# A change to a kernel

A Trainium2 kernel in raw Bass. Each change is traced through the code before it is run; then its result is given, and at the end why.

## The inputs

From the reference program:

~~~python
D_MODEL = 1024
BATCH = 1
SEQ = 256
DEPTH = 1
MEM_LEN = 256
HEAD_DIM = 64
N_HEADS = D_MODEL // HEAD_DIM
N_KV_GROUPS = 4
HEADS_PER_GROUP = N_HEADS // N_KV_GROUPS
CMP_BLOCK = 32
CMP_STRIDE = 16
SEL_BLOCK = 64
SEL_TOP_N = 16
WINDOW = 512
Q_BLOCK = 128
SEL_Q_CHUNK = 16
CONV_CH = D_MODEL
CONV_WIDTH = 31
X_HEADS = 4
X_HEAD_DIM = D_MODEL // X_HEADS
D_FF = int(math.ceil(8 * D_MODEL / 3 / 256)) * 256
REL_BUCKETS = 32
REL_MAX_DIST = 128
EPS = 1e-6
SPLIT_SIZES = (
    2 * CONV_CH,
    N_HEADS * HEAD_DIM,
    N_KV_GROUPS * HEAD_DIM,
    N_KV_GROUPS * HEAD_DIM,
    N_KV_GROUPS * HEAD_DIM,
    N_KV_GROUPS * HEAD_DIM,
    N_KV_GROUPS * HEAD_DIM,
    N_KV_GROUPS * HEAD_DIM,
    3 * N_HEADS,
    D_MODEL,
    D_MODEL,
)
N_IN = sum(SPLIT_SIZES)
SPLIT_POINTS = tuple(int(v) for v in np.cumsum(SPLIT_SIZES)[:-1])
D_MIX = D_MODEL
D_A = D_MIX // 2
D_B = D_MIX - D_A
A_GROUPS = 8
A_GROUP_DIM = D_A // A_GROUPS
CHUNK = 128
B_HEADS = 8
N_KEYS = 128
def setup_inputs(seed=0):
    out = dict(first_inputs(seed))
    for name, value in second_inputs(seed + 1).items():
        if name != "x":
            out[name + "_2"] = value
    return out
def setup_inputs(seed=0):
    import zlib
    import numpy as np
    out = dict(_drawn_inputs(seed))
    spreads = {}
    factors = {'norm_mix_g': 3.104,
     'conv_ln_g': 2.726,
     'norm_x_g': 6.649,
     'ln_v_g_2': 10.55,
     'ln_v_b_2': 9.861,
     'b_spatial_2': 10.412,
     'out_norm_a_g_2': 10.774,
     'out_norm_b_g_2': 10.305,
     'norm2_g_2': 9.936,
     'final_norm_g_2': 8.178,
     'conv_dw_b': 3.234,
     'conv_ln_b': 4.726,
     'norm_ffn_g': 4.305}
    for name, (base, spread) in spreads.items():
        noise = np.random.default_rng([zlib.crc32(name.encode()), seed]).standard_normal(out[name].shape)
        drawn = base * np.exp(spread * noise) if base else spread * noise
        out[name] = __import__('jax').numpy.asarray(drawn.astype(out[name].dtype))
    for name, factor in factors.items():
        out[name] = (out[name] * factor).astype(out[name].dtype)
    return out
~~~

## The kernel

This version passes the check below. Parts that the changes do not touch are left out, as marked.

~~~python
from contextlib import ExitStack
import math
import numpy as np
import concourse.bass as bass
from concourse import mybir
F32 = mybir.dt.float32
F32R = mybir.dt.float32r
U32 = mybir.dt.uint32
ALU = mybir.AluOpType
ACT = mybir.ActivationFunctionType
AX = mybir.AxisListType.X
P = 128
S = 256
TT = S // P
D = 1024
KC = D // P
RING = 4
# ... lines 18 to 20 left out
G, R, HD = 4, 4, 64
NH = G * R
CONV_W = 31
CMP_BLOCK, CMP_STRIDE = 32, 16
NCMP = (S - CMP_BLOCK) // CMP_STRIDE + 1
XH, XHD = 4, 256
FC = 22
# ... lines 28 to 37 stand in the diff
    UNITS += _n
(G_MIX, G_X, G_FFN, G_FINAL, G_NORM1, G_NORM2, CONV_B, CONV_LNG, CONV_LNB, G_OUT2) = range(10)
def build(nc, stream, xT_d, memT_d, cols_d, dw_d, onehot_d, relb_d, pos_d, w1_d, w2_d, ident_d, iota_d,
          lnv_d, rope_d, wsT_d, bs_d, lc_d, skT_d, fg_d, out_d):
    ctx = ExitStack()
    with ctx:
        def sb(name, shape, dt=F32):
            return ctx.enter_context(nc.sbuf_tensor(name, shape, dt))
        def sem(name):
            return ctx.enter_context(nc.semaphore(name))
# ... lines 48 to 52 left out
        h_hi = sb("hidden_hi", [P, 2, S], F32R)
        h_lo = sb("hidden_lo", [P, 2, S], F32R)
        arena = sb("arena", [P, P * S])
        ident = sb("ident", [P, P])
# ... lines 57 to 60 left out
        routeT = sb("routeT", [P, 3, S])
        hot = sb("onehots", [P, 2, 2, 2, P])
# ... lines 63 to 66 left out
        def at(offset, *dims):
            n = int(np.prod(dims))
            v = arena[:, offset:offset + n]
            if len(dims) == 2:
                v = v.rearrange("p (a b) -> p a b", a=dims[0])
            elif len(dims) == 3:
                v = v.rearrange("p (a b c) -> p a b c", a=dims[0], b=dims[1])
            elif len(dims) == 4:
                v = v.rearrange("p (a b c d) -> p a b c d", a=dims[0], b=dims[1], c=dims[2])
            return v
        xT = at(0, KC, S)
# ... lines 78 to 113 left out
        stat = at(13448, 32)
        qk2T = at(13824, 2, 4, S)
        lc = at(15872, TT, S)
        mix = at(16384, 2, TT, 512)
        tmpA = at(18432, TT, 512)
# ... lines 119 to 141 stand in the diff
        fsq = at(2048, TT, D)
        fg = at(4096, D)
        bank = [ctx.enter_context(nc.psum_tensor(f"bank{b}", [P, 512], F32)) for b in range(8)]
        bias_d = nc.dram_tensor("bias_rows", [NH, P, 512], F32, kind="Internal")
# ... lines 146 to 148 left out
        unit_done = sem("unit_done")
        bank_free = [sem(f"bank_free{b}") for b in range(8)]
        act_seq, dve_seq, pool_seq = sem("act_seq"), sem("dve_seq"), sem("pool_seq")
        consts_in, const2_in, lnv_in = sem("consts_in"), sem("const2_in"), sem("lnv_in")
# ... lines 153 to 203 left out
        sk_s = sem("sk_s")
        routed = sem("routed")
        route_t = sem("route_t")
        c_exp = sem("c_exp")
# ... lines 208 to 213 stand in the diff
        fin_copy = sem("fin_copy")
        fin_out = sem("fin_out")
        fg_in = sem("fg_in")
        stored = sem("stored")
        U = FIRST
        (O_MIX, O_MEM, O_CONV, O_Y, O_X, O_XO, O_FFN, O_2, O_MIX2, O_PEER) = range(10)
        FIRST_USE = [U[n] for n in ("uconv", "xk", "pw", "wout", "xq", "xo", "ffn", "ua", "wout2", "wq2")]
        FROM_PSUM = (O_XO, O_MIX2)
        READY = [KC * (k + 1 - sum(f < k for f in FROM_PSUM)) for k in range(10)]
        uses, filled, base = [0] * 8, {}, {}
        def emptied(eng, name):
            b, n = filled[name]
            eng.wait_ge(bank_free[b], n)
        block = ctx.enter_context(nc.Block())
        @block.sync
        def _(sp):
            def load(u, slot, guarded):
                if guarded:
                    sp.wait_ge(lo_ready, u - RING + 1)
                src = stream[u] if isinstance(u, int) else stream[bass.ds(u, 1)].rearrange("a p n -> p (a n)")
# ... lines 234 to 247 left out
        def _(pe):
            def take(b, name=None):
                if uses[b]:
                    pe.wait_ge(bank_free[b], uses[b])
                uses[b] += 1
                if name is not None:
                    filled[name] = (b, uses[b])
            def drained(*banks):
                for b in banks:
                    pe.wait_ge(bank_free[b], uses[b])
# ... lines 258 to 263 left out
            def project_cols(u, b, name=None):
                s = u % RING
                unit(u)
                take(b, name)
                for c in range(KC):
                    c0 = slice(c * P, (c + 1) * P)
                    m = three(bank[b][:, 0:S], w_hi[:, s, c0], w_lo[:, s, c0], a_hi[:, c, :], a_lo[:, c, :],
                              c == 0, c == KC - 1)
                m.then_inc(unit_done, 1)
            def project_rows(u0, b, name):
                for t in range(TT):
                    take(b + t, (name, t))
                for j in range(4):
                    s = (u0 + j) % RING
                    unit(u0 + j)
                    for k in range(2):
                        c = 2 * j + k
                        n0 = slice(k * 512, (k + 1) * 512)
# ... lines 282 to 287 left out
                    m.then_inc(unit_done, 1)
            def operand(k):
                if k in FROM_PSUM:
                    drained(4, 5, 6, 7)
                else:
                    pe.wait_ge(opnd_ready, READY[k])
# ... lines 294 to 305 left out
            cj = 0
# ... lines 307 to 313 left out
            for t in range(TT):
                t0 = slice(t * P, (t + 1) * P)
                take(2 + t, ("gates", t))
                for c in range(KC):
                    n0 = slice(c * P, c * P + 3 * NH)
# ... lines 319 to 322 left out
            m.then_inc(unit_done, 1)
# ... lines 324 to 335 left out
            drained(0)
            take(2, "kcmp")
            pe.matmul(bank[2][:, 0:2 * NCMP], w2[:, 0, :], cmid[:, 0, :], start=True, stop=True).then_inc(cmp_o, 1)
            drained(1)
# ... lines 340 to 428 left out
            for h in range(XH):
# ... lines 430 to 439 left out
                drained(2 + s)
# ... lines 441 to 454 left out
            for b in range(4):
                take(b, ("ffn", b))
                for k in range(2):
                    pe.matmul(bank[b][:, k * S:(k + 1) * S], ident[:], xT[:, 2 * b + k, :], start=k == 0, stop=False,
                              skip_group_check=True)
            operand(O_FFN)
            def ffn_up(u, slot, b, free):
# ... lines 462 to 468 left out
                m.then_inc(unit_done, 1)
            def ffn_down(u, slot, f, par, last=False):
# ... lines 471 to 476 left out
                m.then_inc(unit_done, 1)
            u0 = U["ffn"]
# ... lines 479 to 502 left out
            pe.wait_ge(const2_in, 64)
# ... lines 504 to 519 left out
            drained(0, 1, 6, 7)
# ... lines 521 to 528 left out
            for h in range(H2):
# ... lines 530 to 534 left out
                for kt in range(2):
                    for t in range(TT):
                        m = pe.transpose(bank[2 + s][:, kt * S + t * P:kt * S + (t + 1) * P],
                                         prob2[:, s, t * S + kt * P:t * S + (kt + 1) * P], ident[:])
                m.then_inc(p2t, 1)
                drained(2 + s)
                take(4 + s, ("o2", h))
# ... lines 542 to 547 left out
            for c in range(KC):
                b = 4 + cj % 4
                cj += 1
                take(b, ("mixT", c))
                for t in range(TT):
                    m = pe.transpose(bank[b][:, t * P:(t + 1) * P], mix[:, c // 4, t, (c % 4) * P:(c % 4 + 1) * P], ident[:])
                m.then_inc(mix_t, 1)
            operand(O_MIX2)
            for n in range(8):
# ... lines 557 to 609 stand in the diff
                for c in range(KC):
                    c0 = slice(c * P, (c + 1) * P)
# ... lines 612 to 617 stand in the diff
                for t in range(TT):
                    t0 = slice(t * P, (t + 1) * P)
                    for half in range(2):
                        n0 = slice(half * 512, (half + 1) * 512)
                        o = bank[2 * t + half][:, :]
                        pe.matmul(o, h_hi[:, par, t0], w_hi[:, slot, n0], start=False, stop=False, skip_group_check=True)
# ... lines 624 to 644 stand in the diff
            pool.dma_start(ident[:], ident_d).then_inc(consts_in, 16)
            pool.dma_start(cols[:], cols_d).then_inc(consts_in, 16)
            pool.dma_start(onehot[0:32], onehot_d).then_inc(onehot_in, 16)
            pool.dma_start(relb[0:32], relb_d).then_inc(onehot_in, 16)
# ... lines 649 to 655 left out
            for kv in range(2):
                for half in range(2):
                    r = slice(half * HD, (half + 1) * HD)
# ... lines 659 to 661 left out
            emptied(pool, "brow")
# ... lines 663 to 668 left out
            for h in range(NH):
                pool.dma_start(bias[:, h, :], bass.AP(bias_d, h * P * 512 + P - 1, [[511, P], [1, 384]])).then_inc(bias_in, 16)
            for hh in range(NH):
# ... lines 672 to 674 left out
                for b in range(3):
                    for t in range(TT):
                        n0, n1 = [(0, P), (P, 384)][t] if b < 2 else (t * NCMP, (t + 1) * NCMP)
                        v = prob[:, s, 384 * b + n0:384 * b + n1]
                        ins = pool.tensor_scalar(v, v, rinv[:, s, 2 * b + t:2 * b + t + 1], 1.0, ALU.mult, ALU.mult)
                ins.then_inc(scaled, 1)
            for h in range(XH):
                pool.wait_ge(xs_rinv, h + 1)
                emptied(pool, ("xs", h))
                for t in range(TT):
                    v = xprob[:, h % 2, t * S:(t + 1) * S]
                    ins = pool.tensor_scalar(v, v, rinv[:, h % 2, t:t + 1], 1.0, ALU.mult, ALU.mult)
                ins.then_inc(xs_scaled, 1)
            pool.wait_ge(norm_sum, 3)
            for dst, src in ((wsT, wsT_d), (rope, rope_d), (bs, bs_d), (lc, lc_d)):
                pool.dma_start(dst, src).then_inc(const2_in, 16)
# ... lines 691 to 693 left out
            pool.dma_start(skT, skT_d).then_inc(const2_in, 16)
            pool.dma_start(iota, iota_d).then_inc(const2_in, 16)
# ... lines 696 to 698 left out
        def _(act):
            rounded, seq = [0], [0]
            def hi(u, slot):
                act.wait_ge(landed[slot], (u - slot) * (16 // RING) + 16)
                if not isinstance(u, int) or u >= RING:
                    act.wait_ge(unit_done, u - RING + 1)
                act.activation(w_hi[:, slot, :], raw[:, slot, :], ACT.Copy).then_inc(hi_ready, 1)
            def hi_to(n):
                for u in range(rounded[0], min(n, UNITS)):
                    hi(u, u % RING)
                rounded[0] = max(rounded[0], n)
            def after(ins):
                ins.then_inc(act_seq, 1)
                seq[0] += 1
                act.wait_ge(act_seq, seq[0])
            def from_unit(u):
                hi_to(u + RING)
                act.wait_ge(unit_done, u + 1)
            def copy_cols(name, n, dst, scale=1.0, func=ACT.Copy):
                from_unit(U[name] + n)
                b, _ = filled[(name, n)]
                act.activation(dst, bank[b][:, 0:S], func, scale=scale).then_inc(bank_free[b], 1)
            def copy_rows(name, first, dst, scale=1.0, func=ACT.Copy):
                from_unit(first + 3)
                for t in range(TT):
                    b, _ = filled[(name, t)]
# ... lines 725 to 730 left out
            def operand(k, source, ready, first=0, scale=None):
                hi_to(FIRST_USE[k] + RING - 1)
                act.wait_ge(unit_done, FIRST_USE[k]) if FIRST_USE[k] else None
                for c in range(KC):
                    ready(c)
                    act.activation(a_hi[:, c, :], source(c), ACT.Copy, scale=1.0 if scale is None else scale(c))\
                       .then_inc(opnd_hi, 1)
            def normed_operand(k, n):
                operand(k, lambda c: hf[:, c, :], lambda c: act.wait_ge(norm_out, KC * n + c + 1))
# ... lines 740 to 744 left out
            act.activation(brow[0:NH, 0:S], bank[2][0:NH, 0:S], ACT.Copy).then_inc(bank_free[2], 1)
# ... lines 746 to 749 left out
            for j in range(KC):
# ... lines 751 to 753 left out
                b, _ = filled[("uconv", 2 * j + 1)]
# ... lines 755 to 782 left out
            def nsa_exp(hh):
                s = hh % 2
                act.wait_ge(biased, hh + 1)
                for b in range(3):
                    for t in range(TT):
# ... lines 788 to 790 left out
                        ins = act.activation(v, v, ACT.Exp, bias=mx[:, s, k:k + 1], accum_out=sums[:, s, k:k + 1])
                ins.then_inc(exped, 1)
            nsa_exp(0)
            nsa_exp(1)
            for hh in range(NH):
# ... lines 796 to 798 left out
                act.activation(pT[:, hh % 2, 0, :], bank[2][:, 0:384], ACT.Copy).then_inc(bank_free[2], 1)
# ... lines 800 to 806 left out
            operand(O_CONV, lambda c: sq[:, c, :], lambda c: act.wait_ge(conv_act, c + 1))
            hi_to(U["wout"] + RING - 1)
            operand(O_Y, lambda c: hf[:, c, :], lambda c: act.wait_ge(y_ready, c + 1))
# ... lines 810 to 814 left out
            def x_exp(h):
# ... lines 816 to 819 left out
                for t in range(TT):
                    ins = act.activation(xprob[:, s, t * S:(t + 1) * S], bank[s][:, t * S:(t + 1) * S], ACT.Exp,
                                         bias=mx[:, s, t:t + 1], accum_out=sums[:, s, t:t + 1])
                ins.then_inc(bank_free[s], 1)
            hi_to(U["xo"] + RING - 1)
            x_exp(0)
            for h in range(XH):
# ... lines 827 to 832 left out
                act.activation(xpT[:, s, :], bank[2 + s][:, :], ACT.Copy).then_inc(bank_free[2 + s], 1)
                for k in range(2):
                    c = 2 * h + k
                    act.wait_ge(xo_done, c + 1)
                    b, _ = filled[("xo_in", c)]
                    act.activation(a_hi[:, c, :], bank[b][:, 0:S], ACT.Copy).then_inc(opnd_hi, 1)
# ... lines 839 to 841 left out
            u0 = U["ffn"]
            def ffn_act(u, k, par, f, n):
                b = 4 + 2 * par
                act.wait_ge(unit_done, u + 1)
                if f is not None:
                    act.wait_ge(hid_ready, f)
                act.activation(act2[:, par, :], bank[b][:, 0:S], ACT.Silu).then_inc(bank_free[b], 1)
            def ffn_hi(par, n, k):
                act.wait_ge(bank_free[5 + 2 * par], n)
                act.activation(h_hi[:, par, :], act2[:, par, :], ACT.Copy).then_inc(hid_hi, 1)
            n0 = base["ffn"]
# ... lines 853 to 856 left out
            with act.Fori(0, 5) as i:
                for k in range(4):
                    u, par = u0 + 2 + 3 * k, (k + 1) % 2
# ... lines 860 to 881 left out
            for n in range(2):
                for half in range(2):
                    act.wait_ge(qk_t, 2 * n + half + 1)
                    act.activation(qk2T[:, n, 2 * half:2 * half + 2, :].rearrange("p a b -> p (a b)"), bank[6 + half][:, :],
                                   ACT.Copy).then_inc(bank_free[6 + half], 1)
            def exp2(h):
                s = h % 2
                act.wait_ge(s2_biased, h + 1)
                for t in range(TT):
                    v = prob2[:, s, t * S:(t + 1) * S]
                    ins = act.activation(v, v, ACT.Exp, bias=mx[:, s, t:t + 1], accum_out=sums[:, s, t:t + 1])
                ins.then_inc(s2_exp, 1)
            exp2(0)
            for h in range(H2):
# ... lines 896 to 901 left out
                act.activation(pT2[:, s, :], bank[2 + s][:, :], ACT.Copy).then_inc(bank_free[2 + s], 1)
            row_std(stat[:, 4:8], TT + 1)
            for c in range(KC):
                act.wait_ge(mix_t, c + 1)
                b, _ = filled[("mixT", c)]
                act.activation(a_hi[:, c, :], bank[b][:, 0:S], ACT.Copy, scale=cols[:, G_OUT2, c:c + 1]).then_inc(opnd_hi, 1)
# ... lines 908 to 932 stand in the diff
                act.wait_ge(unit_done, u + 1)
                if n is not None:
                    act.wait_ge(ehid_ready, n)
                act.activation(act2[:, par, :], bank[4 + par][:, 0:S], ACT.Gelu_apprx_tanh).then_inc(bank_free[4 + par], 1)
# ... lines 937 to 956 stand in the diff
        def _(dve):
            split_done, seq = [0], [0]
            def lo(u, slot):
                dve.wait_ge(hi_ready, u + 1)
                dve.tensor_tensor(w_lo[:, slot, :], raw[:, slot, :], w_hi[:, slot, :].bitcast(F32), ALU.subtract)\
                   .then_inc(lo_ready, 1)
            def lo_to(n):
                for u in range(split_done[0], min(n, UNITS)):
                    lo(u, u % RING)
                split_done[0] = max(split_done[0], n)
            def after(ins):
                ins.then_inc(dve_seq, 1)
                seq[0] += 1
                dve.wait_ge(dve_seq, seq[0])
            def from_unit(u):
                lo_to(u + RING)
                dve.wait_ge(unit_done, u + 1)
            def squares(k, n):
                dve.tensor_tensor(sq, xT, xT, ALU.mult).then_inc(norm_sq, 1)
            def rstd(b_name):
                emptied(dve, b_name)
# ... lines 978 to 990 left out
            def residual(name):
                for j in range(KC):
                    from_unit(U[name] + j)
                    b, _ = filled[(name, j)]
                    dve.tensor_tensor(xT[:, j, :], bank[b][:, 0:S], xT[:, j, :], ALU.add).then_inc(bank_free[b], 1)
# ... lines 996 to 1006 left out
            for j in range(KC):
                from_unit(U["uconv"] + 2 * j + 1)
                emptied(dve, ("uconv", 2 * j + 1))
                b, _ = filled[("uconv", 2 * j)]
# ... lines 1011 to 1015 left out
            def tap(n):
                k, c = n // KC, n % KC
                v, w = vconv[:, c, k:k + S], dw[:, c, k:k + 1]
                if k == 0:
                    ins = dve.tensor_scalar(cacc[:, c, :], v, w, cols[:, CONV_B, c:c + 1], ALU.mult, ALU.add)
                else:
                    dve.wait_ge(taps, n - KC + 1)
                    ins = dve.scalar_tensor_tensor(cacc[:, c, :], v, w, cacc[:, c, :], ALU.mult, ALU.add)
                ins.then_inc(taps, 1)
            first, last = U["q"], U["pw"]
# ... lines 1026 to 1044 left out
            def nsa_bias(hh):
# ... lines 1046 to 1049 left out
                for b in range(2):
                    for t in range(TT):
                        n0, n1 = ((0, P), (P, 384))[t]
                        ins = dve.tensor_tensor_reduce(prob[:, s, 384 * b + n0:384 * b + n1], bank[b][:, n0:n1],
                                                       bias[:, hh, P:S] if t == 0 else bias[:, hh, 0:S], 1.0, MAX_FLOOR,
                                                       ALU.add, ALU.max, mx[:, s, 2 * b + t:2 * b + t + 1])
                    ins.then_inc(bank_free[b], 1)
                for t in range(TT):
                    j0 = CMP_BLOCK - 1 + P * (1 - t)
                    ins = dve.tensor_tensor_reduce(prob[:, s, 768 + t * NCMP:768 + (t + 1) * NCMP],
# ... lines 1060 to 1065 left out
                dve.tensor_scalar(mx[:, s, :], mx[:, s, :], -1.0, None, ALU.mult).then_inc(biased, 1)
            def nsa_scale(hh):
# ... lines 1068 to 1072 left out
                dve.tensor_tensor(r3, r3, gates[:, :, hh, :], ALU.mult).then_inc(scale_ready, 1)
            def nsa_gated(c):
                dve.wait_ge(attended, 2 * c + 2)
                b, _ = filled[("o", c)]
                dve.tensor_tensor(gatt[:, c, :], bank[b][:, 0:S], gatt[:, c, :], ALU.mult).then_inc(bank_free[b], 1)
# ... lines 1078 to 1152 left out
            def hidden_rest(par, hi_sem, ready, n):
                dve.wait_ge(hi_sem, n)
                dve.tensor_tensor(h_lo[:, par, :], act2[:, par, :], h_hi[:, par, :].bitcast(F32), ALU.subtract)\
                   .then_inc(ready, 1)
# ... lines 1157 to 1176 left out
            dve.wait_ge(unit_done, U["ua"])
            for b in range(4):
                dve.tensor_copy(xT[:, 2 * b:2 * b + 2, :].rearrange("p a b -> p (a b)"), bank[b][:, :]).then_inc(bank_free[b], 1)
# ... lines 1180 to 1188 left out
            dve.wait_ge(unit_done, U["va"] + 1)
            lo_to(U["q2"] + RING - 1)
            dve.wait_ge(const2_in, 64)
# ... lines 1192 to 1206 left out
            for n, (name, rows) in enumerate((("q2", q2), ("k2", k2))):
                for j in range(4):
                    lo_to(U[name] + j + RING)
                for t in range(TT):
# ... lines 1211 to 1215 left out
                    for k, dst in enumerate((tmpA, tmpB)):
                        ins = dve.tensor_tensor(dst[:, t, :].rearrange("p (a b) -> p a b", b=32), x3,
# ... lines 1218 to 1220 left out
                    ins = dve.tensor_tensor(xh[:, :, 1, :], ca[:, :, 1, :], sa[:, :, 0, :], ALU.add)
                    if t == 0:
                        after(ins)
                ins.then_inc(roped, 1)
# ... lines 1225 to 1227 left out
            for t in range(TT):
                emptied(dve, ("ua", t))
                dve.wait_ge(mixed, t + 1)
                for g in range(8):
                    g0 = slice(g * 64, (g + 1) * 64)
                    ins = dve.scalar_tensor_tensor(mix[:, 0, t, g0], bank[4 + t][:, g0], bs[:, g:g + 1], ua[:, t, g0],
                                                   ALU.add, ALU.mult)
                ins.then_inc(bank_free[4 + t], 1)
            def bias2(h):
# ... lines 1237 to 1240 left out
                for t in range(TT):
                    ins = dve.tensor_tensor_reduce(prob2[:, s, t * S:(t + 1) * S], bank[s][:, t * S:(t + 1) * S], lc[:, t, :],
                                                   1.0, -3e38, ALU.add, ALU.max, mx[:, s, t:t + 1])
                ins.then_inc(bank_free[s], 1)
                emptied(dve, ("s2", h))
                dve.tensor_scalar(mx[:, s, 0:TT], mx[:, s, 0:TT], -1.0, None, ALU.mult).then_inc(s2_biased, 1)
            bias2(0)
            for h in range(H2):
# ... lines 1249 to 1254 left out
                for t in range(TT):
                    ins = dve.tensor_scalar(mix[:, 1, t, h * HD2:(h + 1) * HD2], bank[4 + s][:, t * HD2:(t + 1) * HD2],
                                            rinv[:, s, t:t + 1], None, ALU.mult)
                ins.then_inc(bank_free[4 + s], 1)
            for t in range(TT):
                emptied(dve, ("mixed", t))
            for h in (H2 - 2, H2 - 1):
                emptied(dve, ("o2", h))
            for k in range(2):
                for t in range(TT):
                    after(dve.tensor_tensor_reduce(tmpA[:, 0, :], mix[:, k, t, :], mix[:, k, t, :], 1.0 / 512, 0.0, ALU.mult,
# ... lines 1266 to 1269 left out
            for k in range(2):
                for t in range(TT):
                    dve.tensor_scalar(mix[:, k, t, :], mix[:, k, t, :], stat[:, 4 + 2 * k + t:5 + 2 * k + t], None, ALU.mult)\
                       .then_inc(mix_ready, 1)
            for c in range(KC):
                dve.wait_ge(opnd_hi, KC * O_MIX2 + c + 1)
                b, _ = filled[("mixT", c)]
                dve.scalar_tensor_tensor(a_lo[:, c, :], bank[b][:, 0:S], cols[:, G_OUT2, c:c + 1], a_hi[:, c, :].bitcast(F32),
                                         ALU.mult, ALU.subtract).then_inc(bank_free[b], 1)
            residual("wout2")
# ... lines 1280 to 1287 stand in the diff
                after(dve.max(values[:, 0:8], x))
                dve.max_index(places[:, 0:8], values[:, 0:8], x)
# ... lines 1290 to 1304 stand in the diff
            flat = cidx.rearrange("p a b -> p (a b)")
            dve.tensor_scalar(cpart[:, 0, :], flat, 4, None, ALU.logical_shift_right)
            after(dve.tensor_scalar(cpart[:, 1, :], flat, TOPK - 1, None, ALU.bitwise_and))
# ... lines 1308 to 1318 stand in the diff
            after(dve.reciprocal(psm, psm))
            for t in range(TT):
                w3 = pick[:, 2, t, :].rearrange("p (h k) -> p h k", k=TOPK)
                dve.tensor_tensor(w3, w3, psm[:, t * PH:(t + 1) * PH].unsqueeze(2).to_broadcast([P, PH, TOPK]), ALU.mult)\
# ... lines 1323 to 1359 stand in the diff
                    after(dve.tensor_copy(fin[:, t, half * 512:(half + 1) * 512], bank[2 * t + half][:, :]))
            dve.tensor_tensor_reduce(fsq[:, 0, :], fin[:, 0, :], fin[:, 0, :], 1.0 / D, 0.0, ALU.mult, ALU.add, sums[:, 0, 0:1])\
               .then_inc(fin_copy, 1)
            dve.tensor_tensor_reduce(fsq[:, 1, :], fin[:, 1, :], fin[:, 1, :], 1.0 / D, 0.0, ALU.mult, ALU.add, sums[:, 0, 1:2])\
# ... lines 1364 to 1367 left out
            for t in range(TT):
                dve.scalar_tensor_tensor(fin[:, t, :], fin[:, t, :], sums[:, 0, t:t + 1], fg, ALU.mult, ALU.mult).then_inc(fin_out, 1)
# ... lines 1370 to 1381 left out
def kernel(**inputs):
# ... lines 1383 to 1396 left out
    ffn = [fa[0], fb[0]]
    for f in range(1, FC):
        ffn += [fa[f], fb[f], fd[f - 1]]
    ffn.append(fd[FC - 1])
# ... lines 1401 to 1408 stand in the diff
        c_units(glu), c_units(wq[:, feats]), c_units(wkc), c_units(wvc), c_units(wks), c_units(wkw),
        r_units(np.concatenate([wvs, wvw], axis=1)), c_units(gates), c_units(wgc[:, feats]), c_units(wga[:, feats]),
        c_units(xkv[:, :D]), r_units(xkv[:, D:D + 512]), r_units(xkv[:, D + 512:]),
        c_units(a["conv_pw_w"][0][:, feats]), c_units(a["w_out"][0][feats]), c_units(a["xq_w"][0]), c_units(a["xo_w"][0]),
        np.stack(ffn)] + [r_units(w2i[:, 512 * n:512 * (n + 1)]) for n in range(5)] + [
        c_units(a["w_out_2"][0]), c_units(a["w_query_2"][0]), np.stack(experts)])
# ... lines 1415 to 1427 left out
    host = {
# ... lines 1429 to 1431 left out
        "ident": np.eye(P, dtype=np.float32), "iota": np.tile(np.arange(P, dtype=np.float32), (P, 1)),
# ... lines 1433 to 1445 left out
~~~

## The check

Each version is built for the chip and then run in the instruction-level simulator with its race detector on. The run must end, and the outputs must be finite and agree with the reference within bounds. A version can fail by a data race, a semaphore race, a deadlock, NaN or inf, wrong values, a read of memory that it has not written, or a refusal by the build. The simulator fills memory that was never written with NaN and refuses most reads of bytes that still belong to an earlier tile.

## Change 1, to the kernel above

~~~diff
--- before.py
+++ after.py
@@ -28,10 +28,11 @@
 H2, HD2 = 8, 64
 PH, TOPK, NK = 8, 16, 128
 NEXP = 128
+EARLY = NEXP // 2
 STAGES = [("uconv", 16), ("q", 8), ("kc", 2), ("vc", 2), ("ks", 2), ("kw", 2), ("v", 4), ("gates", 1),
           ("gconv", 8), ("gattn", 8), ("xk", 8), ("xv", 8), ("pw", 8), ("wout", 8), ("xq", 8), ("xo", 8),
           ("ffn", 3 * FC), ("ua", 4), ("va", 4), ("q2", 4), ("k2", 4), ("v2", 4), ("wout2", 8),
-          ("wq2", 16), ("experts", 2 * NEXP)]
+          ("wq2", 2 * PH), ("expert_u", EARLY), ("expert_v", EARLY), ("experts", 2 * (NEXP - EARLY))]
 FIRST, UNITS = {}, 0
 for _name, _n in STAGES:
     FIRST[_name] = UNITS
@@ -119,23 +120,23 @@
         tmpB = at(19456, TT, 512)
         prob2 = at(20480, 2, 512)
         pT2 = at(21504, 2, 512)
-        skT = at(31488, 2, P)
-        qq = at(22528, 2 * PH, S)
-        sc = at(26624, TT, 2 * PH, NK)
-        rest = at(30720, 256)
-        cand = at(6144, TT * PH, TOPK, TOPK)
-        val = at(10240, TT, PH, 2, TOPK)
-        idx = at(10752, TT, PH, 2, TOPK).bitcast(U32)
-        idxf = at(11264, TT, PH, 2, TOPK)
-        cval = at(11776, TT * PH, TOPK)
-        cidx = at(12032, TT * PH, TOPK).bitcast(U32)
-        cpart = at(12288, 2, TT * PH * TOPK).bitcast(U32)
-        cpartf = at(12800, 2, TT * PH * TOPK)
-        pick = at(13824, 3, TT, PH * TOPK)
-        eq = at(15872, P, TOPK)
-        prod = at(17920, PH, TOPK, TOPK)
-        psm = at(19968, TT * PH)
-        iota = at(20224, P)
+        qq = at(16384, 2 * PH, S)
+        eq = at(16384, P, TOPK)
+        prod = at(18432, PH, TOPK, TOPK)
+        sc = at(20480, TT, 2 * PH, NK)
+        cand = at(20480, TT * PH, TOPK, TOPK)
+        rest = at(24576, 256)
+        val = at(24832, TT, PH, 2, TOPK)
+        idx = at(25344, TT, PH, 2, TOPK).bitcast(U32)
+        idxf = at(25856, TT, PH, 2, TOPK)
+        cval = at(26368, TT * PH, TOPK)
+        cidx = at(26624, TT * PH, TOPK).bitcast(U32)
+        cpart = at(26880, 2, TT * PH * TOPK).bitcast(U32)
+        cpartf = at(27392, 2, TT * PH * TOPK)
+        pick = at(27904, 3, TT, PH * TOPK)
+        psm = at(28672, TT * PH)
+        iota = at(28688, P)
+        skT = at(28816, 2, P)
         iota_k = sb("iota_k", [P, P], mybir.dt.bfloat16)
         wall = at(0, P, S)
         fin = at(0, TT, D)
@@ -208,6 +209,7 @@
         c_sub = sem("c_sub")
         hot_ready = sem("hot_ready")
         wall_ps = sem("wall_ps")
+        wall_copied = sem("wall_copied")
         prod_e = sem("prod_e")
         ehid_hi = sem("ehid_hi")
         ehid_ready = sem("ehid_ready")
@@ -557,53 +559,28 @@
                 project_cols(U["wout2"] + n, 4 + cj % 4, ("wout2", n))
                 cj += 1
             norm(5)
-            operand(O_PEER)
-            for n in range(16):
-                project_cols(U["wq2"] + n, 4 + cj % 4, ("wq2", n))
-                cj += 1
-            pe.wait_ge(const2_in, 96)
-            drained(4, 5, 6, 7)
-            for t in range(TT):
-                for n in range(4):
-                    b = n % 4
-                    take(b, ("sk", t, n))
-                    for j in range(4):
-                        hp = 4 * n + j
-                        m = pe.matmul(bank[b][:, j * NK:(j + 1) * NK], qq[:, hp, t * P:(t + 1) * P], skT[:, hp % 2, :],
-                                      start=True, stop=True)
-                    m.then_inc(sk_s, 1)
-            for t in range(TT):
-                pe.wait_ge(routed, t + 1)
-                take(4 + t, ("route", t))
-                for n in range(3):
-                    m = pe.transpose(bank[4 + t][:, n * P:(n + 1) * P], pick[:, n, t, :], ident[:])
-                m.then_inc(route_t, 1)
-            drained(4, 5)
             for t in range(TT):
                 for half in range(2):
                     b = 2 * t + half
                     take(b)
                     for j in range(4):
-                        m = pe.matmul(bank[b][:, j * P:(j + 1) * P], xT[:, 4 * half + j, t * P:(t + 1) * P], ident[:],
-                                      start=j == 0, stop=False, skip_group_check=True)
-                m.then_inc(wall_ps, 1)
-            for b in (4, 5):
-                uses[b] += 1
-            base["wall"] = uses[4:6]
-            with pe.Fori(0, S // 8) as i:
-                for q in range(2):
-                    pe.wait_ge(bank_free[4 + q], i + (uses[4 + q] - 1))
-                    for j in range(4):
-                        n = 4 * q + j
-                        pair, k = n // 2, n % 2
-                        if k == 0:
-                            pe.wait_ge(hot_ready, i * 4 + (pair + 1))
-                        m = pe.matmul(bank[4 + q][:, j * P:(j + 1) * P], hot[:, pair % 2, k, 1, :], hot[:, pair % 2, k, 0, :],
-                                      start=True, stop=True)
-                        if k == 1:
-                            m.then_inc(wall_ps, 1)
-            for b in (4, 5):
-                uses[b] += S // 8 - 1
+                        pe.matmul(bank[b][:, j * P:(j + 1) * P], xT[:, 4 * half + j, t * P:(t + 1) * P], ident[:],
+                                  start=j == 0, stop=False, skip_group_check=True)
+            operand(O_PEER)
+            def subkey_scores(hp):
+                b = 6 + hp % 2
+                emptied(pe, ("wq2", hp))
+                take(b, ("sk", hp))
+                for t in range(TT):
+                    m = pe.matmul(bank[b][:, t * NK:(t + 1) * NK], qq[:, hp, t * P:(t + 1) * P], skT[:, hp % 2, :],
+                                  start=True, stop=True)
+                m.then_inc(sk_s, 1)
+            pe.wait_ge(const2_in, 96)
+            for n in range(2 * PH):
+                project_cols(U["wq2"] + n, 4 + n % 2, ("wq2", n))
+                if n:
+                    subkey_scores(n - 1)
+            subkey_scores(2 * PH - 1)
             def expert_up(u, slot, b, free):
                 pe.wait_ge(lo_ready, u + 1)
                 pe.wait_ge(bank_free[b], free)
@@ -612,6 +589,34 @@
                     m = three(bank[b][:, 0:S], w_hi[:, slot, c0], w_lo[:, slot, c0], a_hi[:, c, :], a_lo[:, c, :],
                               c == 0, c == KC - 1)
                 m.then_inc(unit_done, 1)
+            u0 = U["expert_u"]
+            with pe.Fori(0, EARLY // RING) as i:
+                for k in range(RING):
+                    b = 4 + k % 2
+                    expert_up(i * RING + (u0 + k), (u0 + k) % RING, b, i * 2 + (uses[b] + k // 2))
+            for b in (4, 5):
+                uses[b] += EARLY // 2
+            for t in range(TT):
+                pe.wait_ge(routed, t + 1)
+                take(6 + t, ("route", t))
+                for n in range(3):
+                    m = pe.transpose(bank[6 + t][:, n * P:(n + 1) * P], pick[:, n, t, :], ident[:])
+                m.then_inc(route_t, 1)
+            with pe.Fori(0, S // 8) as i:
+                for q in range(2):
+                    pe.wait_ge(bank_free[6 + q], i + uses[6 + q])
+                    for j in range(4):
+                        n = 4 * q + j
+                        pair, k = n // 2, n % 2
+                        if k == 0:
+                            pe.wait_ge(hot_ready, i * 4 + (pair + 1))
+                        m = pe.matmul(bank[6 + q][:, j * P:(j + 1) * P], hot[:, pair % 2, k, 1, :], hot[:, pair % 2, k, 0, :],
+                                      start=True, stop=True)
+                        if k == 1:
+                            m.then_inc(wall_ps, 1)
+            for b in (6, 7):
+                uses[b] += S // 8
+            base["wall"] = uses[6:8]
             def expert_down(u, slot, n, par, last=False):
                 pe.wait_ge(lo_ready, u + 1)
                 pe.wait_ge(ehid_ready, n + 1)
@@ -624,21 +629,26 @@
                         pe.matmul(o, h_hi[:, par, t0], w_lo[:, slot, n0], start=False, stop=False, skip_group_check=True)
                         m = pe.matmul(o, h_lo[:, par, t0], w_hi[:, slot, n0], start=False, stop=last, skip_group_check=True)
                 m.then_inc(unit_done, 1)
+            u0 = U["expert_v"]
+            with pe.Fori(0, EARLY // RING) as i:
+                for k in range(RING):
+                    expert_down(i * RING + (u0 + k), (u0 + k) % RING, i * RING + k, k % 2)
+            late = NEXP - EARLY
             u0 = U["experts"]
             base["experts"] = uses[4:6]
             expert_up(u0, u0 % RING, 4, uses[4])
-            with pe.Fori(0, NEXP // 2 - 1) as i:
+            with pe.Fori(0, late // 2 - 1) as i:
                 for k in range(2):
                     b = 4 + (k + 1) % 2
                     had = uses[b] + (1 if k == 1 else 0)
                     u = u0 + 1 + 2 * k
                     expert_up(i * 4 + u, u % RING, b, i + had)
-                    expert_down(i * 4 + (u + 1), (u + 1) % RING, i * 2 + k, k % 2)
-            n = NEXP - 1
+                    expert_down(i * 4 + (u + 1), (u + 1) % RING, i * 2 + (EARLY + k), k % 2)
+            n = late - 1
             u = u0 + 1 + 2 * (n - 1)
             expert_up(u, u % RING, 5, uses[5] + n // 2)
-            expert_down(u + 1, (u + 1) % RING, n - 1, (n - 1) % 2)
-            expert_down(u + 2, (u + 2) % RING, n, n % 2, last=True)
+            expert_down(u + 1, (u + 1) % RING, EARLY + n - 1, (n - 1) % 2)
+            expert_down(u + 2, (u + 2) % RING, EARLY + n, n % 2, last=True)
         @block.gpsimd
         def _(pool):
             pool.dma_start(xT, xT_d).then_inc(x_in, 16)
@@ -908,25 +918,54 @@
             hi_to(U["wq2"] + RING - 1)
             norm(5)
             normed_operand(O_PEER, 5)
-            for j in range(16):
+            def subkey_copy(hp):
+                act.wait_ge(sk_s, hp + 1)
+                b, _ = filled[("sk", hp)]
+                act.activation(sc[:, :, hp, :], bank[b][:, 0:S].rearrange("p (t k) -> p t k", t=TT), ACT.Copy)\
+                   .then_inc(bank_free[b], 1)
+            for j in range(2 * PH):
                 copy_cols("wq2", j, qq[:, j, :])
-            for t in range(TT):
-                for n in range(4):
-                    act.wait_ge(sk_s, 4 * t + n + 1)
-                    b, _ = filled[("sk", t, n)]
-                    act.activation(sc[:, t, 4 * n:4 * n + 4, :].rearrange("p a b -> p (a b)"), bank[b][:, :], ACT.Copy)\
-                       .then_inc(bank_free[b], 1)
+                if j:
+                    subkey_copy(j - 1)
+            subkey_copy(2 * PH - 1)
+            u0 = U["expert_u"]
+            with act.Fori(0, EARLY // RING) as i:
+                for k in range(RING):
+                    u = u0 + k
+                    hi(i * RING + (u + 3), (u + 3) % RING)
+                    act.wait_ge(unit_done, i * RING + (u + 1))
+                    act.activation(wall[:, bass.ds(i * RING + k, 1), :].rearrange("p a t -> p (a t)"), bank[4 + k % 2][:, 0:S],
+                                   ACT.Gelu_apprx_tanh).then_inc(bank_free[4 + k % 2], 1)
             act.wait_ge(c_sub, 1)
             act.activation(pick[:, 2, :, :], pick[:, 2, :, :], ACT.Exp).then_inc(c_exp, 1)
             for t in range(TT):
                 act.wait_ge(route_t, t + 1)
-                act.activation(routeT[:, :, t * P:(t + 1) * P], bank[4 + t][:, 0:384].rearrange("p (a b) -> p a b", a=3), ACT.Copy)\
-                   .then_inc(bank_free[4 + t], 1)
+                act.activation(routeT[:, :, t * P:(t + 1) * P], bank[6 + t][:, 0:384].rearrange("p (a b) -> p a b", a=3), ACT.Copy)\
+                   .then_inc(bank_free[6 + t], 1)
             with act.Fori(0, S // 8) as i:
                 for q in range(2):
-                    act.wait_ge(wall_ps, i * 4 + (2 + 2 * q + 2))
-                    act.activation(wall[:, :, bass.ds(i * 8 + 4 * q, 4)].rearrange("p i t -> p t i"),
-                                   bank[4 + q][:, :].rearrange("p (t i) -> p t i", t=4), ACT.Copy).then_inc(bank_free[4 + q], 1)
+                    act.wait_ge(wall_ps, i * 4 + (2 * q + 2))
+                    act.activation(wall[:, EARLY:, bass.ds(i * 8 + 4 * q, 4)].rearrange("p i t -> p t i"),
+                                   bank[6 + q][:, :].rearrange("p (t i) -> p t i", t=4)[:, :, EARLY:], ACT.Copy)\
+                       .then_inc(wall_copied, 1)
+            u0 = U["expert_v"]
+            for q in range(2):
+                act.wait_ge(bank_free[6 + q], base["wall"][q])
+            def early_hi(n, par):
+                act.activation(h_hi[:, par, :], wall[:, bass.ds(n, 1), :].rearrange("p a t -> p (a t)"), ACT.Copy)\
+                   .then_inc(ehid_hi, 1)
+            early_hi(0, 0)
+            with act.Fori(0, EARLY // RING - 1) as i:
+                for k in range(RING):
+                    act.wait_ge(unit_done, i * RING + (u0 + k))
+                    early_hi(i * RING + (k + 1), (k + 1) % 2)
+                    hi(i * RING + (u0 + k + 3), (u0 + k + 3) % RING)
+            for n in range(EARLY - RING, EARLY):
+                if n + 1 < EARLY:
+                    act.wait_ge(unit_done, u0 + n)
+                    early_hi(n + 1, (n + 1) % 2)
+                hi(u0 + n + 3, (u0 + n + 3) % RING)
+            rounded[0] = u0 + EARLY + 3
             u0 = U["experts"]
             n0 = base["experts"]
             def expert_gelu(u, par, n):
@@ -937,20 +976,20 @@
             def expert_hi(par, n):
                 act.wait_ge(prod_e, n + 1)
                 act.activation(h_hi[:, par, :], act2[:, par, :], ACT.Copy).then_inc(ehid_hi, 1)
-            hi_to(u0 + RING - 1)
             expert_gelu(u0, 0, None)
             hi(u0 + 3, (u0 + 3) % RING)
             expert_hi(0, 0)
-            with act.Fori(0, NEXP // 2 - 1) as i:
+            late = NEXP - EARLY
+            with act.Fori(0, late // 2 - 1) as i:
                 for k in range(2):
                     u, par = u0 + 1 + 2 * k, (k + 1) % 2
                     hi(i * 4 + (u + 3), (u + 3) % RING)
-                    expert_gelu(i * 4 + u, par, i * 2 + (k + 1))
+                    expert_gelu(i * 4 + u, par, i * 2 + (EARLY + k + 1))
                     hi(i * 4 + (u + 4), (u + 4) % RING)
                     expert_hi(par, i * 2 + (1 + k))
-            n = NEXP - 1
+            n = late - 1
             u = u0 + 1 + 2 * (n - 1)
-            expert_gelu(u, 1, n)
+            expert_gelu(u, 1, EARLY + n)
             expert_hi(1, n)
             row_std(sums[:, 0, 0:TT], TT + 2)
         @block.vector
@@ -1280,8 +1319,6 @@
             squares(0, 5)
             normed(5, G_NORM2, hf)
             operand_rest(O_PEER, lambda c: hf[:, c, :])
-            for j in range(16):
-                from_unit(U["wq2"] + j)
             dve.wait_ge(const2_in, 96)
             after(dve.tensor_copy(iota_k[:], iota))
             def top16(x, values, places, spare):
@@ -1290,15 +1327,24 @@
                 after(dve.match_replace(spare, values[:, 0:8], x, -3.4e38))
                 after(dve.max(values[:, 8:16], spare))
                 after(dve.max_index(places[:, 8:16], values[:, 8:16], spare))
-            for t in range(TT):
-                for hp in range(2 * PH):
-                    emptied(dve, ("sk", t, hp // 4))
+            for hp in range(2 * PH):
+                if hp == 0:
+                    from_unit(U["wq2"])
+                if hp + 1 < 2 * PH:
+                    from_unit(U["wq2"] + hp + 1)
+                emptied(dve, ("sk", hp))
+                for t in range(TT):
                     top16(sc[:, t, hp, :], val[:, t, hp // 2, hp % 2, :], idx[:, t, hp // 2, hp % 2, :], rest[:, 0:NK])
+            end = U["expert_v"] + RING - 1
+            def early_lo(k):
+                lo_to(min(split_done[0] + k, end))
             after(dve.tensor_copy(idxf, idx))
+            early_lo(2)
             for t in range(TT):
                 after(dve.tensor_tensor(cand[:, t * PH:(t + 1) * PH, :, :], val[:, t, :, 0, :].unsqueeze(3).to_broadcast([P, PH, TOPK, TOPK]),
                                         val[:, t, :, 1, :].unsqueeze(2).to_broadcast([P, PH, TOPK, TOPK]), ALU.add))
             for n in range(TT * PH):
+                early_lo(2)
                 top16(cand[:, n, :, :].rearrange("p a b -> p (a b)"), cval[:, n, :], cidx[:, n, :], rest)
             dve.tensor_tensor(pick[:, 2, :, :].rearrange("p t (h k) -> p (t h) k", k=TOPK), cval,
                               cval[:, :, 0:1].to_broadcast([P, TT * PH, TOPK]), ALU.subtract).then_inc(c_sub, 1)
@@ -1308,11 +1354,15 @@
             after(dve.tensor_copy(cpartf, cpart))
             for t in range(TT):
                 for k in range(2):
+                    early_lo(2)
                     after(dve.tensor_tensor(eq, cpartf[:, k, t * P:(t + 1) * P].unsqueeze(2).to_broadcast([P, P, TOPK]),
                                             iota_k[:, 0:TOPK].unsqueeze(1).to_broadcast([P, P, TOPK]), ALU.is_equal))
+                    early_lo(2)
                     after(dve.tensor_tensor(prod, eq.rearrange("p (h k) j -> p h k j", h=PH),
                                             idxf[:, t, :, k, :].unsqueeze(2).to_broadcast([P, PH, TOPK, TOPK]), ALU.mult))
+                    early_lo(2)
                     after(dve.tensor_reduce(pick[:, k, t, :], prod.rearrange("p h k j -> p (h k) j"), AX, ALU.add))
+            lo_to(end)
             dve.wait_ge(c_exp, 1)
             w3 = pick[:, 2, :, :].rearrange("p t (h k) -> p (t h) k", k=TOPK)
             after(dve.tensor_reduce(psm, w3, AX, ALU.add))
@@ -1323,37 +1373,71 @@
                    .then_inc(routed, 1)
             for t in range(TT):
                 emptied(dve, ("route", t))
-            with dve.Fori(0, S // 8) as i:
-                for pair in range(4):
-                    dve.wait_ge(wall_ps, i * 4 + (pair + 1))
-                    for k in range(2):
-                        def r(n):
-                            return routeT[:, n, bass.ds(i * 8 + (2 * pair + k), 1)]
-                        dve.tensor_scalar(hot[:, pair % 2, k, 0, :], iota_k[:], r(0), r(2), ALU.is_equal, ALU.mult)
-                        ins = dve.tensor_scalar(hot[:, pair % 2, k, 1, :], iota_k[:], r(1), None, ALU.is_equal)
-                    ins.then_inc(hot_ready, 1)
-            u0, n0, nw = U["experts"], base["experts"], base["wall"]
-            def expert_product(par, tile, n, done):
+            def pair_hots(i, pair, guard):
+                if guard is not None:
+                    dve.wait_ge(wall_ps, guard)
+                for k in range(2):
+                    def r(n):
+                        return routeT[:, n, bass.ds(i * 8 + (2 * pair + k), 1)]
+                    dve.tensor_scalar(hot[:, pair % 2, k, 0, :], iota_k[:], r(0), r(2), ALU.is_equal, ALU.mult)
+                    ins = dve.tensor_scalar(hot[:, pair % 2, k, 1, :], iota_k[:], r(1), None, ALU.is_equal)
+                ins.then_inc(hot_ready, 1)
+            def weighted(i, q):
+                dve.wait_ge(wall_copied, i * 2 + (q + 1))
+                v = wall[:, 0:EARLY, bass.ds(i * 8 + 4 * q, 4)]
+                w = bank[6 + q][:, :].rearrange("p (t i) -> p i t", t=4)[:, 0:EARLY, :]
+                dve.tensor_tensor(v, w, v, ALU.mult).then_inc(bank_free[6 + q], 1)
+            pair_hots(0, 0, None)
+            pair_hots(0, 1, None)
+            last = S // 8 - 1
+            with dve.Fori(0, last) as i:
+                pair_hots(i, 2, i * 4 + 1)
+                pair_hots(i, 3, i * 4 + 2)
+                weighted(i, 0)
+                pair_hots(i + 1, 0, i * 4 + 3)
+                pair_hots(i + 1, 1, i * 4 + 4)
+                weighted(i, 1)
+            pair_hots(last, 2, last * 4 + 1)
+            pair_hots(last, 3, last * 4 + 2)
+            weighted(last, 0)
+            weighted(last, 1)
+            u0 = U["expert_v"]
+            for q in range(2):
+                dve.wait_ge(bank_free[6 + q], base["wall"][q])
+            def early_rest(n, par):
+                dve.wait_ge(ehid_hi, n + 1)
+                dve.tensor_tensor(h_lo[:, par, :], wall[:, bass.ds(n, 1), :].rearrange("p a t -> p (a t)"),
+                                  h_hi[:, par, :].bitcast(F32), ALU.subtract).then_inc(ehid_ready, 1)
+            early_rest(0, 0)
+            with dve.Fori(0, EARLY // RING - 1) as i:
+                for k in range(RING):
+                    early_rest(i * RING + (k + 1), (k + 1) % 2)
+                    lo(i * RING + (u0 + k + 3), (u0 + k + 3) % RING)
+            for n in range(EARLY - RING, EARLY):
+                if n + 1 < EARLY:
+                    early_rest(n + 1, (n + 1) % 2)
+                lo(u0 + n + 3, (u0 + n + 3) % RING)
+            split_done[0] = u0 + EARLY + 3
+            u0, n0 = U["experts"], base["experts"]
+            def expert_product(par, tile, n):
                 dve.wait_ge(bank_free[4 + par], n)
                 w = wall[:, bass.ds(tile, 1), :].rearrange("p a t -> p (a t)")
                 dve.tensor_tensor(act2[:, par, :], act2[:, par, :], w, ALU.mult).then_inc(prod_e, 1)
-            lo_to(u0 + RING - 1)
-            for b in (4, 5):
-                dve.wait_ge(bank_free[b], n0[b - 4])
-            expert_product(0, 0, n0[0] + 1, 0)
+            expert_product(0, EARLY, n0[0] + 1)
             lo(u0 + 3, (u0 + 3) % RING)
-            hidden_rest(0, ehid_hi, ehid_ready, 1)
-            with dve.Fori(0, NEXP // 2 - 1) as i:
+            hidden_rest(0, ehid_hi, ehid_ready, EARLY + 1)
+            late = NEXP - EARLY
+            with dve.Fori(0, late // 2 - 1) as i:
                 for k in range(2):
                     u, par = u0 + 1 + 2 * k, (k + 1) % 2
                     lo(i * 4 + (u + 3), (u + 3) % RING)
-                    expert_product(par, i * 2 + (1 + k), i + (n0[par] + 1 + (k + 1) // 2), 0)
+                    expert_product(par, i * 2 + (EARLY + 1 + k), i + (n0[par] + 1 + (k + 1) // 2))
                     lo(i * 4 + (u + 4), (u + 4) % RING)
-                    hidden_rest(par, ehid_hi, ehid_ready, i * 2 + (k + 2))
-            n = NEXP - 1
-            expert_product(1, n, n0[1] + 1 + n // 2, 0)
+                    hidden_rest(par, ehid_hi, ehid_ready, i * 2 + (EARLY + k + 2))
+            n = late - 1
+            expert_product(1, EARLY + n, n0[1] + 1 + n // 2)
             hidden_rest(1, ehid_hi, ehid_ready, NEXP)
-            dve.wait_ge(prod_e, NEXP)
+            dve.wait_ge(prod_e, NEXP - EARLY)
             dve.wait_ge(unit_done, UNITS)
             for t in range(TT):
                 for half in range(2):
@@ -1401,8 +1485,8 @@
     w2i = a["w_in_2"][0]
     eu = a["expert_u_2"][0].reshape(NEXP, P, KC, P).transpose(0, 3, 2, 1).reshape(NEXP, P, D)
     ev = a["expert_v_2"][0].reshape(NEXP, P, D)
-    experts = [eu[0]]
-    for n in range(1, NEXP):
+    experts = [*eu[:EARLY], *ev[:EARLY], eu[EARLY]]
+    for n in range(EARLY + 1, NEXP):
         experts += [eu[n], ev[n - 1]]
     experts.append(ev[NEXP - 1])
     stream = np.concatenate([
~~~

### Trace

1. Hunks in order.
- `EARLY = 64`; stages become `wq2` 16, `expert_u` 64, `expert_v` 64, `experts` 128 units.
- Arena offsets move: `qq` and `eq` 16384, `prod` 18432, `sc` and `cand` 20480, `rest` 24576 up to `skT` 28816..29072; `iota` 28688..28816.
- New semaphore `wall_copied`.
- PE: xT seeding of banks 0-3 moves before `operand(O_PEER)`; `wq2` on banks 4/5; sub-key scores, route and wall matmuls on banks 6/7; new `expert_up` and `expert_down` loops.
- ACT: `subkey_copy`, early Gelu into `wall[:, 0:64, :]`, wall copy of rows 64.. only, `early_hi`.
- DVE: `top16` per hp, `early_lo`, `pair_hots`, `weighted`, `early_rest`, shifted counts.
- Host: new order of `experts`.

2. Unit numbers. Stages before `ffn` sum to 109; `ffn` 66 gives `ua` 175, `wout2` 195, `wq2` 203, `expert_u` 219, `expert_v` 283, `experts` 347, UNITS 475. Host list: 64 + 64 + 1 + 2·63 + 1 = 256 units, in PE's order.

3. Seeding from xT against the Gelu writes. `wall` row n covers arena 256n..256n+256, so rows 0-63 are 0..16384 and include `xT` (0..2048). The seeding matmuls precede unit 219 on PE. The Trainium skill, "PSUM — Partial Sum Buffer", states that matmuls complete in program order, so `unit_done` 220 closes the reads. DVE's `normed` reads precede `opnd_ready`, which PE waits on. Each seeded bank gets `start=j == 0` once; the later columns overwrite where the bit is clear and set it, so `expert_down` accumulates, and banks 0-3 have no other matmul between. Everything routing needs now lies at or above 16384.

4. `iota` and `skT` are loaded by Pool after `pool.wait_ge(norm_sum, 3)` and possibly a wait in lines 691 to 693. Does 28688..29072 hold live data then? Printed buffers end at `pT2` 22528. The placements in lines 78 to 113 are left out, so this stays undecided.

5. `qq` over `mix`, `tmpA`, `tmpB` (16384..20480). ACT writes `qq` after `unit_done` 204. `mix` was read by PE transposes and DVE, all upstream of `wout2` and `norm(5)`. `sc` over `prob2`/`pT2` is written later still, behind `sk_s`.

6. Sub-key chain. PE: project n, then `emptied(pe, ("wq2", n-1))`, scores n-1. ACT: `copy_cols` j, then `subkey_copy(j-1)` waiting `sk_s` j. `project_cols` n needs bank 4+n%2 freed by copy n-2, already done. DVE at hp runs `from_unit(203+hp+1)`: `lo_to(208+hp)` does lo 207+hp, needing hi 207+hp; ACT's `copy_cols` j=hp+1 does `hi_to(208+hp)`, whose hi waits `unit_done` 204+hp, project hp. No cycle. After j=15, `rounded` = 222; DVE at hp=14 leaves `split_done` = 222.

7. `eq`, `prod` over `qq`; `cand` over `sc`. DVE waits `emptied(dve, ("sk", 15))`, which follows all PE reads of `qq` and ACT's `qq` writes that PE waited on. Each `top16` ends in `after`, covering the earlier DVE reads of `sc` before `cand` is written.

8. Early up loop. ACT does hi 222..285 (i=0,k=0: 222, waits `unit_done` 219; last: 60+222+3 = 285, waits 282). DVE `early_lo`: 2 + 32 + 24 = 58, reaching 280; `lo_to(286)` finishes. PE free count `i*2 + uses[b] + k//2` matches one Gelu increment per use: 32 per bank, `uses += 32`. Gelu of unit 219 on bank 4 follows `take`-style wait for copy 14. DVE increments `c_sub` after lo 255, ACT waits for it only after its loop; DVE waits `c_exp` after `lo_to(286)`, whose hi's are all inside ACT's loop. The chain runs through.

9. Route and wall on banks 6/7. Let c be `uses[6+q]` after the route `take`. Trip i waits `bank_free` ≥ i+c: trip 0 the routeT copy, trip i `weighted(i-1,q)`. `wall_ps` now counts only pairs: ACT waits 4i+2q+2. `pair_hots(i,2)` overwrites `hot` slot 0 after pair 4i (`wall_ps` 4i+1); `pair_hots(i+1,0)` after pair 4i+2 (4i+3); (i+1,1) after 4i+4. `hot_ready` order is 0,1,2,3 per trip. Deadlock check at trip 0: PE q=0 needs hot 1,2; q=1 needs hot 3,4, made before `weighted(0,0)`; trip 1 q=0 needs `weighted(0,0)` and hot 5, both next on DVE. Last trip 31 runs outside the loop with guards 125, 126.

10. PSUM readers. ACT reads bank 6+q, increments `wall_copied` (2i+q+1); `weighted` reads only after that, and PE rewrites after `weighted`'s `bank_free`. One PSUM input per DVE op, shapes [P,64,4] all round. `weighted` reads Gelu rows: the Gelus were waited on by PE via `bank_free[4+..]` except the last two (rows 62, 63); `wall_copied` and `c_exp` come from later ACT instructions on the same strict FIFO queue, with DVE waiting on those completions. The passing code's pattern `dve.wait_ge(unit_done...)` is PE only, so this rests on ACT finishing in order, as counting semaphores like `hi_ready` already assume.

11. Wall rows 64-127 (16384..32768) overwrite `pick`, `psm`, `iota`, `eq`. ACT writes after `wall_ps` 2, behind `hot_ready`, behind DVE's `emptied(("route", t))`, behind the transposes of `pick`, behind `routed`. `routeT`, `hot`, `iota_k` are separate tensors. Layout: bank is (t, i), partition is the key k=1; `wall[p, i, t]` as before.

12. Early down. ACT and DVE both wait `bank_free[6+q]` ≥ c+32. `early_hi(n+1)` waits `unit_done` 283+n, meaning unit 282+n, down n-1, which read the same parity of `h_hi`. DVE's read of `h_hi` for n-1 precedes `ehid_ready` n, which that down waited on. `early_rest(n+1)` writes `h_lo` after `ehid_hi` n+2, so after the same unit. hi(286+n) waits `unit_done` 283+n. Loop covers n=0..59, tail 60..63, last hi 349; `rounded` 350. `early_hi(0,0)` has no unit wait, but FFN use of `h_hi` is long behind.

13. Handover to late experts. `expert_gelu(347, 0, None)` waits `unit_done` 348, after all early downs, so `expert_hi(0,0)` may overwrite parity 0. `act2` had no early use. `ehid_hi` is 64 before, `hidden_rest` waits 65; `prod_e` starts at 1. PE down waits `ehid_ready` 64+k+2i+1. Late loop: 31 trips, last hi 120+350+4 = 474 = UNITS-1. Tail: u = 472, `uses[5]+31`; bank 5 frees in the loop are 31. DVE tail waits `n0[1]+32`; `ehid_hi` 128; `prod_e` 64. The removed `bank_free[4,5]` waits guarded the wall copy; now `weighted` waited `wall_copied` 64. Each `bank_free` has sequential incrementers, each gated by PE's refill.

14. Values. Early hidden is gelu(u)·weight, stored in place, split hi/lo; late experts use wall row `EARLY+…`. Final `fin` at 0..2048 is written after `unit_done` 475.

15. No printed line yields a fault. The riskiest new access is `weighted` reading rows 62/63 and bank 6+q, closed by `dve.wait_ge(wall_copied, i * 2 + (q + 1))`; the placement in step 4 depends on lines left out. The forecast is a pass.

Verdict before the run: it passes the check (chance of passing: 66 in 100).

### Result

The version passed the check.

## Why change 1 passed

A near version failed with a data race:

~~~text
PsumBankConflict: PSUM bank conflict (core 0): DVE READ(bank6) and the earlier Activation READ(bank6) both use PSUM bank 6, partitions 0-31, and nothing orders them: the earlier instruction is Activation instruction #750 and engine DVE is only synchronized with Activation instructions through #749.
Prior Instruction I-7036 : ACT Activation out=[dt.float32@arena_set:R[Activation_tmp_7034][[32768, 128], [1, 4], [256, 64]]] in=[dt.float32@bank6_set+64:[[512, 128], [128, 4], [1, 64]], 0, 1, 0] func=ActivationFunctionType.Copy  update:S[bank_free6]++1
[cut]
~~~

From that version to this one:

~~~diff
--- before.py
+++ after.py
@@ -210,4 +210,5 @@
         hot_ready = sem("hot_ready")
         wall_ps = sem("wall_ps")
+        wall_copied = sem("wall_copied")
         prod_e = sem("prod_e")
         ehid_hi = sem("ehid_hi")
@@ -604,5 +605,5 @@
             with pe.Fori(0, S // 8) as i:
                 for q in range(2):
-                    pe.wait_ge(bank_free[6 + q], i * 2 + uses[6 + q])
+                    pe.wait_ge(bank_free[6 + q], i + uses[6 + q])
                     for j in range(4):
                         n = 4 * q + j
@@ -615,5 +616,5 @@
                             m.then_inc(wall_ps, 1)
             for b in (6, 7):
-                uses[b] += 2 * (S // 8)
+                uses[b] += S // 8
             base["wall"] = uses[6:8]
             def expert_down(u, slot, n, par, last=False):
@@ -947,5 +948,5 @@
                     act.activation(wall[:, EARLY:, bass.ds(i * 8 + 4 * q, 4)].rearrange("p i t -> p t i"),
                                    bank[6 + q][:, :].rearrange("p (t i) -> p t i", t=4)[:, :, EARLY:], ACT.Copy)\
-                       .then_inc(bank_free[6 + q], 1)
+                       .then_inc(wall_copied, 1)
             u0 = U["expert_v"]
             for q in range(2):
@@ -1383,5 +1384,5 @@
                 ins.then_inc(hot_ready, 1)
             def weighted(i, q):
-                dve.wait_ge(wall_ps, i * 4 + (2 * q + 2))
+                dve.wait_ge(wall_copied, i * 2 + (q + 1))
                 v = wall[:, 0:EARLY, bass.ds(i * 8 + 4 * q, 4)]
                 w = bank[6 + q][:, :].rearrange("p (t i) -> p i t", t=4)[:, 0:EARLY, :]
~~~

The easiest place to break is the wall loop, where banks 6 and 7 now have two readers: ACT copies the columns `[:, :, EARLY:]` into `wall`, and DVE's `weighted` reads `[:, 0:EARLY, :]` of the same bank. The deciding rule is in the Trainium skill, "PSUM — Partial Sum Buffer": two engines on one bank and quadrant at once collide, read against read included, even on disjoint columns.

In the near version both readers waited only on `wall_ps` at `i * 4 + (2 * q + 2)`, so nothing ordered them. The message names that pair: a DVE read of `bank6` and ACT's Copy from `bank6_set+64`, which updates `bank_free6`. Message and skill page agree.

Here the readers form a chain. ACT's copy ends in `.then_inc(wall_copied, 1)`, and `weighted` starts with `dve.wait_ge(wall_copied, i * 2 + (q + 1))`: 1 and 2 on trip 0, 63 and 64 on trip 31. Only `weighted` then increments `bank_free[6 + q]` in the loop, once per trip, which matches PE's `i + uses[6 + q]` and `uses[b] += S // 8`. The same wait follows ACT's `Gelu_apprx_tanh` writes to rows 0 to 63, which `weighted` multiplies in place. No run on a chip is shown.

The trace in hindsight. The forecast was right. Step 10 decided it: ACT's read, then `weighted`, then PE's refill, tied by `wall_copied`.

Step 2 is false in its sum. The stages before `ffn` add up to 101, not 109, so `ua` is 167, `wout2` 187, `wq2` 195, `expert_u` 211, `expert_v` 275, `experts` 339 and UNITS 467. Every absolute unit number taken from it in steps 3, 5, 6, 8, 12, 13 and 14 is 8 too high. The shift is uniform and a multiple of `RING`, so the slots, the order and the verdict are unaffected.

Step 6 holds apart from that shift. In the trace's numbering, `copy_cols` with j = hp+1 calls `from_unit(204+hp)`, so `hi_to(208+hp)` reaches hi 207+hp, which waits 207+hp−4+1 = 204+hp. That count is reached when unit 203+hp, project hp, is done, as the step says.

Step 4 rested on left-out placements; the pass shows no clash at 28688..29072 in the simulator. Step 10's reliance on ACT finishing in order for rows 62 and 63 was accepted by the race detector, which settles nothing about the chip.

To carry over. When a change gives one PSUM bank and quadrant readers on two engines, check that something orders one reader after the other, as a wait on a semaphore the other increments does here, even for disjoint columns; both waiting on the matmul's semaphore does not order them. Then recount the bank's free count per trip.
